# A change to a kernel

A Trainium2 kernel in raw Bass. Each change is traced through the code before it is run; then its result is given, and at the end why.

## The inputs

From the reference program:

~~~python
D_MODEL = 1024
BATCH = 1
SEQ = 1024
DEPTH = 1
DEC_BATCH = 8
DEC_SEQ = 8
PAST_LEN = 512
PAGE_SIZE = 128
HEAD_DIM = 64
N_MIXERS = 4
GROUP_W = D_MODEL // N_MIXERS
GROUP_HEADS = GROUP_W // HEAD_DIM
CHUNK = 128
Q_BLOCK = 128
CMP_LEN = 32
CMP_STRIDE = 16
CMP_HID = 128
SEL_LEN = 64
SEL_TOPK = 16
WINDOW = 512
CONV_W = 3
N_EXPERTS = 16
N_GROUPS = 4
EXP_PER_GROUP = N_EXPERTS // N_GROUPS
TOP_K = 2
D_EXPERT = D_MODEL // 4
FORGET_BIAS_INIT = 2.0
LN_EPS = 1e-5
SCALE = HEAD_DIM ** -0.5
NEG = -1e30
BIG = 1e30
DEEPNORM_ALPHA = (2 * DEPTH) ** 0.25
DEEPNORM_BETA = (8 * DEPTH) ** -0.25
SPLIT_SIZES = (GROUP_W, GROUP_W, GROUP_W, GROUP_W, GROUP_W, GROUP_HEADS, GROUP_W, 6 * HEAD_DIM, 3 * GROUP_HEADS, GROUP_W, GROUP_W, GROUP_W)
P_IN = sum(SPLIT_SIZES)
kernel_name = 'hybrid_gmlp_fox_nsa_conv_moe_step'
f32 = jnp.float32
~~~

The reference program's inputs, by name, type and shape:

~~~text
x_prompt: float32 [1, 1024, 1024]
x_sample: float32 [8, 8, 1024]
cache_fox_kv: float32 [1, 40, 128, 2, 4, 64]
cache_fox_logf: float32 [1, 40, 128, 4]
cache_nsa_kv: float32 [1, 40, 128, 4, 64]
state_nsa_win: float32 [1, 8, 512, 2, 64]
state_conv: float32 [1, 8, 2, 256]
page_table: int32 [8, 4]
w_in: float32 [1, 1024, 2704]
fox_b_f: float32 [1, 4]
gmlp_w_s: float32 [1, 4, 128, 128]
gmlp_b_s: float32 [1, 4, 128]
nsa_cmp_pe: float32 [1, 2, 32, 64]
nsa_cmp_w1: float32 [1, 2, 2048, 128]
nsa_cmp_w2: float32 [1, 2, 128, 64]
conv_w: float32 [1, 3, 256]
w_out: float32 [1, 1024, 1024]
ln_g: float32 [1, 2, 1024]
ln_b: float32 [1, 2, 1024]
w_router: float32 [1024, 16]
w_exp_gate: float32 [1, 16, 1024, 256]
w_exp_up: float32 [1, 16, 1024, 256]
w_exp_down: float32 [1, 16, 256, 1024]
~~~

## The kernel

This version passes the check below. Parts that the changes do not touch are left out, as marked.

~~~python
from contextlib import ExitStack
import concourse.bass as bass
from concourse import mybir
ALU = mybir.AluOpType
ACT = mybir.ActivationFunctionType
F32 = mybir.dt.float32
BF16 = mybir.dt.bfloat16
I32 = mybir.dt.int32
AX = mybir.AxisListType
P = 128
NEG = -1e30
LN_EPS = 1e-5
def build(nc, x_prompt, x_sample, cache_fox_kv, cache_fox_logf, cache_nsa_kv, state_nsa_win, state_conv,
# ... lines 14 to 17 left out
    SEQ, D = x_prompt.shape[1], x_prompt.shape[2]
# ... lines 19 to 21 left out
    KD = D // P
# ... lines 23 to 43 left out
    with ctx:
        def sb(name, shape, dt=F32):
            return ctx.enter_context(nc.sbuf_tensor(name, shape, dt))
        def sem(name):
            return ctx.enter_context(nc.semaphore(name))
        psum_all = ctx.enter_context(nc.psum_tensor("psum_all", [P, 8, 512], F32))
        psum = [psum_all[:, i, :] for i in range(8)]
        def banks(i, n):
            return psum_all[:, i:i + n, :].rearrange("p i n -> p (i n)")
        arena = sb("arena", [P, 46124])
        def at(off, *dims, part=P):
# ... lines 55 to 57 left out
            v = arena[0:part, off:off + n]
            names = " ".join(f"d{i}" for i in range(len(dims)))
            return v.rearrange(f"p ({names}) -> p {names}", **{f"d{i}": d for i, d in enumerate(dims)}) if len(dims) > 1 else v
        R_X = 0
        R_W = R_X + KD * TOK
# ... lines 63 to 65 left out
        R_UV = R_XR + 2 * D + 2 * 512
# ... lines 67 to 77 left out
        x_rows = at(R_XR, 2, D)
        xT = at(R_X, KD, TOK)
        w_buf = at(R_W, 2, KD * 512)
        uv = at(R_UV, TILES, 2 * GW)
        qk_rows = at(R_XR + 2 * D, 2, 2 * GW)
# ... lines 83 to 214 left out
        kcvc_T = at(R_X, 2, UNIT // 2, NU + 2)
# ... lines 216 to 225 left out
        fox_cache = at(R_X, 4 * NPG, 2 * GW)
# ... lines 227 to 241 left out
        o_m = at(R_NQ + D, 4, GW)
        o_nsa = at(R_NQ + D + 4 * GW, 2, DH)
        o_coef = at(R_NQ + D + 4 * GW + 2 * DH, 2, H)
# ... lines 245 to 297 left out
        ALPHA = 2 ** 0.25
        NE, F = w_router.shape[1], w_exp_gate.shape[3]
        EG = 4
        layer = at(R_W, TILES, D)
        R_WO = R_W + TILES * D
        wo = at(R_WO, KD, D)
        x1T = at(R_X, KD, TOK)
        x_res = at(R_NR, 2, D)
        mix_T = at(R_NR + 2 * D, 2, 2, P)
        ln_row = [at(R_NR + 2 * D + 4 * P, 2, D), at(R_WO + 2 * KD * F + F // P * D, 2, D)]
# ... lines 308 to 331 left out
        normed = sem("normed")
        x1_turned = sem("x1_turned")
        x1T_dve = sem("x1T_dve")
        x1T_act = sem("x1T_act")
        logits_done = sem("logits_done")
        rmax_ready = sem("rmax_ready")
        rexp_ready = sem("rexp_ready")
        TOP_K = 2
        MAX_SLOTS = (TOP_K * TOK + NE * (P - 1)) // P
        MIN_SLOTS = -(-TOP_K * TOK // P)
        NSL = MAX_SLOTS + 1
        x1_dram = nc.dram_tensor("x1_scratch", [TOK, D], F32, kind="Internal").ap()
        y_dram = nc.dram_tensor("slot_rows", [NSL, P, D], F32, kind="Internal").ap()
        slot_tok = sb("slot_tok", [P, NSL], I32)
        slot_gate = sb("slot_gate", [P, NSL])
        slot_of = sb("slot_of", [P, TOP_K * TILES], I32)
        T_UPTO, T_LAST = NSL, NSL + NE
        table = sb("table", [1, NSL + NE + 2], I32)
        free = [R_R1 + 3 * TILES + NE]
        def more(*dims):
            off = free[0]
            n = 1
            for d in dims:
                n *= d
            free[0] += n
            assert free[0] <= R_SK
            return at(off, *dims)
        no_rows = at(R_UV, D)
        no_rows_ready = sem("no_rows_ready")
        rest_cleared = sem("rest_cleared")
        lo_hot = at(R_UV, TOP_K * TILES, P)
        hot = more(TOP_K, TILES, NE)
        picked = more((TILES + 1) * NE // 2).bitcast(BF16).rearrange("p (t e) -> p t e", e=NE)
        ones_bf, tri_bf = more(P // 2).bitcast(BF16), more(P // 2).bitcast(BF16)
        pair_sums = more(TILES * EG, 6)
        le16 = more(NE, NE)
        le16_x = more(NE, NE)
        over = more(NE, TILES - 1)
        n_tiles, upto, alt16 = more(NE), more(NE), more(NE)
        pos16 = more(TILES, NE)
        pos_x = more(TOP_K * TILES, NE)
        pos, lo_pos, hi_cnt = [more(TOP_K * TILES) for _ in range(3)]
        ge_tile = more(TOP_K * TILES, NSL + 1)
        hi_hot = more(TOP_K * TILES, NSL)
        slot_vals = more(TOP_K * TILES, 2 * NSL)
        iota_f = more(P)
        iota_p = more(NSL + 1)
        tok_f = more(TILES)
        gate2 = more(TOP_K, TILES)
        e_cmp = more(NSL, NE - 1)[0:1]
        e_f = more(NSL + NE + 2)[0:1]
        N_EW = 3
        R_EW = [R_WO + i * KD * D for i in range(N_EW)]
        loads_of = [len(range(i, NE, N_EW)) for i in range(N_EW)]
        x_slot = at(R_X, D)
        xT_slot = at(R_X + 2 * D, KD, P)
# ... lines 388 to 393 stand in the diff
        EW_FIRST = [0, 16, 16]
        picked_ready = sem("picked_ready")
        ranked = sem("ranked")
        hots_ready = sem("hots_ready")
        slots_done = sem("slots_done")
        slots_ready = sem("slots_ready")
        x1_stored = sem("x1_stored")
        xs_in = sem("xs_in")
        tok_now = sb("tok_now", [P, 1], I32)
        tok_set = sem("tok_set")
        xs_turned = sem("xs_turned")
        xs_dve = sem("xs_dve")
        xs_act = sem("xs_act")
        hid_done = sem("hid_done")
        sil_ready = sem("sil_ready")
        h_ready = sem("h_ready")
        h_turned = sem("h_turned")
# ... lines 411 to 417 stand in the diff
        def last_tile(eng):
            return eng.value_load(table[0:1, T_LAST:T_LAST + 1], min_val=MIN_SLOTS - 1, max_val=MAX_SLOTS - 1)
        consts_ready = sem("consts_ready")
        x_loaded = [sem(f"x_loaded{i}") for i in range(2)]
        w_loaded = [sem(f"w_loaded{i}") for i in range(2)]
        w_half_loaded = sem("w_half_loaded")
        small_loaded = sem("small_loaded")
        turned = sem("turned")
        turn_copied = sem("turn_copied")
        proj_done = sem("proj_done")
        proj_copied = sem("proj_copied")
        dve_step = sem("dve_step")
        var_ready = sem("var_ready")
        lnv_ready = sem("lnv_ready")
        rstd_ready = sem("rstd_ready")
        v_ready = sem("v_ready")
        zg_done = sem("zg_done")
        zg_used = sem("zg_used")
        ws_turned = sem("ws_turned")
        ws_copied = sem("ws_copied")
        ws_masked = sem("ws_masked")
        z_used = sem("z_used")
        out_sem = sem("out_stored")
        outs_n = [0]
        GROUPS = [(A_U, 512), (B_Q, 512), (B_V, GW + H), (C_Q, GW), (C_KV, 6 * DH + 12)]
        LOADS = [[(c, w)] for c, w in GROUPS] + [[(D_H + f * P, P), (D_C + f * P, P), (D_B + f * P, P)]
                                                 for f in range(2)]
        NRG = len(GROUPS)
        N_ROWJ = NRG * TILES
        CHUNKS = [(0, 512), (512, 512), (SEQ, NS)]
        def w_view(g):
            n = sum(w for _, w in LOADS[g])
            return w_buf[:, g % 2, 0:KD * n].rearrange("p (k n) -> p k n", k=KD)
        def tok0(t):
            return t * P
        def halves(t, w):
            return [(0, 0, w)] if t < NT else [(0, 0, w // 2), (NS, w // 2, w - w // 2)]
        def w_last_use(g):
            return (g + 1) * TILES if g < NRG else N_ROWJ + 9 * (g - NRG + 1)
        k_stored = [sem(f"k_stored{i}") for i in range(2)]
        lf_past_in = sem("lf_past_in")
        def tail(sp):
            sp.wait_ge(k_stored[0], 16 * ((TILES + 1) // 2))
            sp.wait_ge(k_stored[1], 16 * (TILES // 2))
            sp.wait_ge(out_sem, 16 * outs_n[0])
            sp.wait_ge(conv_stored, 16 * 2 * (1 + NB))
        pool_step = sem("pool_step")
        ws_s_ready = sem("ws_s_ready")
        ws_loaded = sem("ws_loaded")
        def gate_rows(pe, t):
            n = rows_of[t]
            bank = psum[4 + t % 2]
            pe.wait_ge(v_ready, t + 1)
            if t == 0:
                pe.wait_ge(ws_masked, 1)
                pe.wait_ge(turn_copied, 2 * TILES - 1)
# ... lines 474 to 494 left out
        def copy_units(copy, src, u0):
            n = src.shape[-1] // UNIT
            for c in range(2):
                for odd in range(2):
                    ins = copy(kcvc_T[odd * DH:(odd + 1) * DH, c, :, u0:u0 + n],
                               src[c * DH:(c + 1) * DH, :].rearrange("p (u r o) -> p o r u", r=UNIT // 2, o=2)[:, odd])
            return ins
        def bank_units(copy, q):
            return copy_units(copy, psum[4 + q % 2], q * (512 // UNIT))
        def copy_keys(eng, copy, k):
# ... lines 505 to 508 left out
            return copy(KTs[0:rows, k % 4, :], psum[4 + k % 2][0:rows, :])
        act_step = sem("act_step")
        y_stored = sem("y_stored")
        def load_expert(sp, e, i):
            def src(w):
                return (w[0, e] if isinstance(e, int) else w[0, bass.ds(e, 1)].rearrange("o a b -> (o a) b")
# ... lines 515 to 518 left out
            sp.dma_start(at(R_EW[i] + KD * 2 * F, F // P, D), src(w_exp_down)).then_inc(ew_in[i], 16)
        block = ctx.enter_context(nc.Block())
        @block.sync
        def _(sp):
# ... lines 523 to 599 left out
            def load_pages(cache, dst, n, first, done):
                with sp.Fori(0, n // NPG) as i:
                    table = [sp.value_load(pages[0:1, bass.ds(i * NPG + (first + k), 1)], min_val=0, max_val=NPOOL - 1)
                             for k in range(NPG)]
                    for k, page in enumerate(table):
                        sp.dma_start(dst[:, bass.ds(i * NPG + k, 1), :], cache[bass.ds(page, 1)]).then_inc(done, 16)
# ... lines 606 to 667 left out
            sp.wait_ge(xs_in, 16)
            load_expert(sp, 2, 2)
            sp.wait_ge(no_rows_ready, 1)
            sp.wait_ge(down_done, 2)
            with sp.Fori(last_tile(sp) + 1, NSL) as t:
                sp.dma_start(y_dram[bass.ds(t, 1)].rearrange("s p d -> (s p) d"), no_rows[:]).then_inc(rest_cleared, 16)
            def next_expert(turn, i):
                done = sp.value_load(table[0:1, bass.ds(turn * N_EW + (T_UPTO + i), 1)], min_val=0, max_val=MAX_SLOTS)
                done, arrived = sp.to_reg(done + 1), sp.to_reg(turn * 48 + (48 + EW_FIRST[i]))
                sp.wait_ge(down_done, done)
                sp.wait_ge(ew_in[i], arrived)
                load_expert(sp, turn * N_EW + (N_EW + i), i)
            with sp.Fori(0, NE // N_EW - 1) as turn:
# ... lines 681 to 692 left out
        def _(pool):
# ... lines 694 to 714 left out
            pool.affine_select(out=causal_T[:], in_=zeros_bf[:], compare_op=ALU.is_ge, fill=NEG, base=0,
                               pattern=[[1, P]], channel_multiplier=-1).then_inc(split_consts, 1)
            pool.affine_select(out=far_T[:], in_=zeros_bf[:], compare_op=ALU.is_gt, fill=NEG, base=0,
                               pattern=[[-1, P]], channel_multiplier=1).then_inc(split_consts, 1)
            pool.memset(cmp_m[:], 0.0).then_inc(pool_step, 1)
            pool.memset(same[:], 1.0).then_inc(pool_step, 1)
            pool.memset(later[:], 1.0).then_inc(pool_step, 1)
            pool.memset(spread[:], 0.0).then_inc(pool_step, 1)
            pool.memset(lf_new[:], 1.0).then_inc(pool_step, 1)
            pool.wait_ge(pool_step, 9)
            pool.affine_select(out=cmp_m[:], in_=cmp_m[:], compare_op=ALU.is_ge, fill=NEG, base=1 - CMP_LEN,
                               pattern=[[P, NT], [-UNIT, NC_P]], channel_multiplier=1).then_inc(masks_ready, 1)
            pool.affine_select(out=any_cmp[:], in_=ones[:, 0:1], compare_op=ALU.is_ge, fill=0.0, base=1 - CMP_LEN,
                               pattern=[[0, 1]], channel_multiplier=1).then_inc(masks_ready, 1)
            pool.affine_select(out=later[:, PAST - P:PAST], in_=later[:, PAST - P:PAST], compare_op=ALU.is_gt, fill=0.0,
                               base=0, pattern=[[-1, P]], channel_multiplier=1).then_inc(masks_ready, 1)
            pool.affine_select(out=same[:], in_=same[:], compare_op=ALU.is_ge, fill=0.0, base=0,
                               pattern=[[-TN, NB], [-1, TN]], channel_multiplier=1).then_inc(masks_ready, 1)
            for g in range(2):
                base = -4 * TN * g
                pool.affine_select(out=spread[:, g, :], in_=spread[:, g, :], compare_op=ALU.not_equal, fill=1.0,
                                   base=base, pattern=[[-TN, 4], [0, H], [-1, TN]], channel_multiplier=1
                                   ).then_inc(masks_ready, 1)
                pool.affine_select(out=lf_new[:, g, :], in_=lf_new[:, g, :], compare_op=ALU.is_ge, fill=0.0,
                                   base=base, pattern=[[-TN, 4], [0, H], [0, TN]], channel_multiplier=1
                                   ).then_inc(masks_ready, 1)
            pool.wait_ge(masks_ready, 8)
            pool.affine_select(out=same[:], in_=same[:], compare_op=ALU.is_ge, fill=0.0, base=TN - 1,
                               pattern=[[TN, NB], [0, TN]], channel_multiplier=-1).then_inc(masks_ready, 1)
            for g in range(2):
                pool.affine_select(out=lf_new[:, g, :], in_=lf_new[:, g, :], compare_op=ALU.is_ge, fill=0.0,
                                   base=4 * TN * g, pattern=[[TN, 4], [0, H], [1, TN]], channel_multiplier=-1
                                   ).then_inc(masks_ready, 1)
            pool.iota(iota_i[:], pattern=[[1, P]], base=0, channel_multiplier=0).then_inc(masks_ready, 1)
            pool.iota(tok_i[:], pattern=[[P, TILES]], base=0, channel_multiplier=1).then_inc(masks_ready, 1)
            pool.wait_ge(ws_copied, 1)
            pool.affine_select(out=ws_T[:], in_=ws_T[:], compare_op=ALU.is_ge, fill=0.0, base=0,
                               pattern=[[0, H], [1, P]], channel_multiplier=-1).then_inc(ws_masked, 1)
            pool.memset(ws_s[:], 0.0).then_inc(pool_step, 1)
            pool.wait_ge(pool_step, 10)
            pool.wait_ge(ws_masked, 1)
            for b in range(NB):
                pool.dma_start(ws_s[TN * b:TN * b + TN, :, TN * b:TN * b + TN], ws_T[0:TN, :, 0:TN]
                               ).then_inc(ws_s_ready, 16)
            pool.wait_ge(z_used, 12)
            pool.wait_ge(conv_stored, 16 * 2 * (1 + NB))
            pool.memset(nsa_shift, 0.0).then_inc(rows_cleared, 1)
            def gather_x1(col, n):
                pool.tensor_copy(tok_now[:], slot_tok[:, col]).then_inc(tok_set, 1)
                pool.wait_ge(x1_stored, 16 * TILES)
                pool.wait_ge(tok_set, n)
                pool.indirect_dma_start(x_slot[:], None, x1_dram,
                                        bass.IndirectOffsetOnAxis(ap=tok_now[:], axis=0)).then_inc(xs_in, 16)
            pool.wait_ge(slots_ready, 1)
            gather_x1(slice(0, 1), 1)
            last = last_tile(pool)
            rest = pool.value_load(table[0:1, T_LAST + 1:T_LAST + 2], min_val=1, max_val=NSL - MIN_SLOTS)
# ... lines 772 to 777 stand in the diff
            for i in range(N_EW):
                pool.wait_ge(ew_in[i], 48 * loads_of[i] + EW_FIRST[i])
            pool.wait_ge(ys_stored, stored)
            pool.wait_ge(rest_cleared, cleared)
            rows = y_dram.rearrange("s p d -> (s p) d")
            for t in range(TILES):
                n = rows_of[t]
                for k in range(TOP_K):
                    c = k * TILES + t
                    pool.indirect_dma_start(y_pair[0:n, t, k, :], None, rows,
                                            bass.IndirectOffsetOnAxis(ap=slot_of[0:n, c:c + 1], axis=0)
                                            ).then_inc(yp_in[t], 16)
            for t in range(1, TILES, 2):
                n = rows_of[t]
                v = layer[0:n, t, :]
                pool.wait_ge(gained, t + 1)
                pool.tensor_tensor(v, v, ln_row[1][0:n, 1, :], ALU.add).then_inc(odd_normed, 1)
        @block.scalar
        def _(act):
            act.dma_start(ws_rows, gmlp_w_s[0].rearrange("h t s -> t h s")).then_inc(ws_loaded, 16)
            act.dma_start(bs[:, 0, :], gmlp_b_s[0].rearrange("h t -> t h"),
                          allow_slow_non_contiguous=True).then_inc(small_loaded, 16)
            for b in range(NB):
                act.dma_start(bs[TN * b:TN * b + TN, 1, :], gmlp_b_s[0, :, 0:TN].rearrange("h t -> t h"),
                              allow_slow_non_contiguous=True).then_inc(small_loaded, 16)
            act.dma_start(bias_f[:], fox_b_f[0].partition_broadcast(P)).then_inc(small_loaded, 16)
            for f in range(2):
                act.dma_start(cw[:, f, :], conv_w[0, :, f * P:(f + 1) * P].rearrange("j p -> p j"),
                              allow_slow_non_contiguous=True).then_inc(small_loaded, 16)
            for f in range(2):
                for b in range(NB):
                    act.dma_start(z_s[:, f, b, 0:2], state_conv[0, b, :, f * P:(f + 1) * P].rearrange("j p -> p j"),
                                  allow_slow_non_contiguous=True).then_inc(small_loaded, 16)
            for t in range(TILES):
                act.wait_ge(proj_done, t + 1)
                n = rows_of[t]
                for p0, c0, cn in halves(t, 2 * GW):
                    ins = nc.scalar.activation(uv[0:n, t, c0:c0 + cn], psum[t % 4][p0:p0 + n, 0:cn], ACT.Gelu_apprx_tanh)
                ins.then_inc(proj_copied, 1)
            act.wait_ge(var_ready, TILES + 1)
            nc.scalar.activation(ln_stat[:, :, :, 1], ln_stat[:, :, :, 1], ACT.Ln, bias=lnc[:, 0:1]).then_inc(lnv_ready, 1)
            act.wait_ge(lnv_ready, 1)
            nc.scalar.activation(ln_stat[:, :, :, 1], ln_stat[:, :, :, 1], ACT.Exp, scale=-0.5).then_inc(rstd_ready, 1)
            j = TILES
            for g in range(1, NRG):
                for t in range(TILES):
                    n, w = rows_of[t], GROUPS[g][1]
                    act.wait_ge(proj_done, j + 1)
                    if g == 1 and t >= 2:
                        act.wait_ge(turned, TILES + t - 1)
                        act.wait_ge(k_stored[t % 2], 16 * (t // 2))
                    if g == 1 and t < 2:
                        act.wait_ge(ws_turned, 1)
                    if g == 3:
                        act.wait_ge(turned, 2 * TILES + max(t - 1, 0))
                        if t < 2:
# ... lines 834 to 843 left out
                    if g == 3 and t < NT:
                        nc.scalar.copy(qk_rows[:, t % 2, :].rearrange("p (h b d) -> p h b d", h=H, b=2),
                                       ps[:, 0:GW].rearrange("p (h d) -> p h d", h=H).unsqueeze(2).to_broadcast([P, H, 2, DH])
                                       ).then_inc(proj_copied, 1)
                    else:
                        for p0, c0, cn in halves(t, w):
                            rows = min(cn, out.shape[-1] - c0)
                            ins = nc.scalar.copy(out[:, c0:c0 + rows], ps[p0:p0 + n, 0:rows])
                            if rows < cn:
                                ins = nc.scalar.copy(b_f[0:n, :, t], ps[p0:p0 + n, rows:cn])
# ... lines 854 to 865 left out
            for f in range(2):
                if f:
                    act.wait_ge(z_used, 3)
                for c, (c0, cn) in enumerate(CHUNKS):
                    act.wait_ge(proj_done, N_ROWJ + 9 * f + c + 1)
                    nc.scalar.copy(dh_T[c], psum[(N_ROWJ + 9 * f + c) % 4][:, 0:cn]).then_inc(proj_copied, 1)
# ... lines 872 to 877 left out
            def sum_exps(i):
                (k0, k1), n = stat_keys(i)
                act.wait_ge(st_max, i + 1)
                for x, (first, col) in enumerate(zip((k0, k1), stat_cols(i))):
                    S = banks(4 * (i % 2) + 2 * x, 2)[:, first * P:n * P]
# ... lines 883 to 892 left out
            def exp_work(u):
# ... lines 894 to 906 left out
                else:
                    w = 1024 if with_win(u) else 512
                    nc.scalar.activation(PW[:, u % 4].rearrange("p b n -> p (b n)")[:, 0:w],
                                         banks(2 * (u % 3), 2)[:, 0:w], ACT.Exp).then_inc(w_exp, 1)
            for u in range(N_WK):
                exp_work(u)
            for q in range(1, 2 + NB, 2):
                act.wait_ge(cc_turned, q + 1)
                bank_units(nc.scalar.copy, q).then_inc(cc_act, 1)
            act.wait_ge(comp_done, 2)
            act.wait_ge(conv_stored, 16 * 2 * (1 + NB))
            for c in range(2):
                ins = nc.scalar.copy(hid_bias[:, c:c + 1], psum[c][:, NU:NU + 1])
# ... lines 920 to 923 left out
                                     bias=hid_bias[:, c:c + 1]).then_inc(hid_ready, 1)
            act.wait_ge(cmp_proj, 1)
            nc.scalar.copy(cmpT_k[:, 0:NCB], psum[2][0:DH, 0:NCB])
            nc.scalar.copy(cmp_v_p[0:NC_P, :], psum[3][0:NC_P, 0:DH])
            nc.scalar.copy(cmp_v_s[0:NC_S], psum[4][0:NC_S, 0:NB * DH].rearrange("p (b d) -> p b d", b=NB)
                           ).then_inc(cmp_kv, 1)
            for qt in range(NT + 1):
                if qt < NT:
                    act.wait_ge(c_shifted, qt + 1)
                    v = P_buf[:, qt % 2, 0:H * NC_P]
                    nc.scalar.activation(v, v, ACT.Exp).then_inc(c_exp, 1)
                if qt >= 1:
                    act.wait_ge(c_turned, qt)
                    if qt >= 3:
                        act.wait_ge(c_out, qt - 2)
                    nc.scalar.copy(PT_buf[0:NC_P, (qt - 1) % 2, 0:512], psum[4 + (qt - 1) % 2][0:NC_P, :]
                                   ).then_inc(c_pt, 1)
            k = 0
            for u, (br, g) in enumerate(sjobs):
                while k < len(units) and units[k][0] == u:
                    if k % 2:
                        copy_keys(act, nc.scalar.copy, k).then_inc(kt_act, 1)
                    k += 1
                act.wait_ge(smax_ready, u + 1)
                if u >= 2:
                    act.wait_ge(sp_turned, u - 1)
                    act.wait_ge(so_done, u - 1)
                w = NC_S if br == "cmp" else SW
                nc.scalar.activation(Ps[:, u % 2, 0:w], banks(2 * (u % 2), 2)[:, 0:w], ACT.Exp,
                                     bias=s_stat[:, u % 2, 0:1], accum_out=s_stat[:, u % 2, 1:2]).then_inc(sp_ready, 1)
            steps = [1]
            def link(ins):
                steps[0] += 1
                ins.then_inc(act_step, 1)
                act.wait_ge(act_step, steps[0])
            def deviation(i, t):
                n, m = rows_of[t], TILES * i + t
                st = ln2_s[0:n, t, :] if i else ln_s[0:n, t % 2, :]
                act.wait_ge(mean_ready, m + 1)
                link(nc.scalar.activation(banks(2 * (m % 2), 2)[0:n, :], layer[0:n, t, :], ACT.Square, bias=st[:, 1:2],
                                          accum_out=st[:, 2:3]))
                nc.scalar.activation(st[:, 2:3], st[:, 2:3], ACT.Sqrt, bias=lnc[0:n, 0:1], scale=1.0 / D).then_inc(std_ready, 1)
            def after_turn(t):
                n = rows_of[t]
                act.wait_ge(x1_turned, t + 1)
                nc.scalar.copy(x1T[:, 0:4, tok0(t):tok0(t) + n],
                               psum[6][:].rearrange("p (k n) -> p k n", k=4)[:, :, 0:n]).then_inc(x1T_act, 1)
            act.wait_ge(ys_ready, 1)
            for t in range(TILES + 1):
                if t < TILES:
                    deviation(0, t)
                if t >= 1:
                    after_turn(t - 1)
            act.wait_ge(rmax_ready, 1)
            pv = probs[:].rearrange("p t e -> p (t e)")
            nc.scalar.activation(pv, pv, ACT.Exp).then_inc(rexp_ready, 1)
# ... lines 980 to 1001 stand in the diff
                    store_rows(t)
# ... lines 1003 to 1013 stand in the diff
                v = layer[0:n, t, :]
                act.wait_ge(scale_ready, t + 1)
                nc.scalar.activation(v, v, ACT.Identity, scale=ln2_s[0:n, t, 3:4], bias=ln2_s[0:n, t, 0:1]).then_inc(scaled, 1)
            for t in range(TILES + 1):
                if t < TILES:
                    deviation(1, t)
                if t >= 1:
                    scale(t - 1)
        @block.tensor
        def _(pe):
            def turn_x(t):
                n = rows_of[t]
                pe.wait_ge(x_loaded[t % 2], 16 * (t // 2 + 1))
                if t >= 2:
                    pe.wait_ge(turn_copied, t - 1)
                for k in range(KD):
                    ins = nc.tensor.transpose(psum[4 + 2 * (t % 2) + k // 4][:, (k % 4) * P:(k % 4) * P + n],
                                              x_rows[0:n, t % 2, k * P:(k + 1) * P], ident[0:n, 0:n])
                ins.then_inc(turned, 1)
            def project_rows(g, t):
                j = g * TILES + t
                n, w = rows_of[t], GROUPS[g][1]
                if (g, t) == (0, 0):
                    pe.wait_ge(w_half_loaded, 16)
                elif t == 0:
                    pe.wait_ge(w_loaded[g % 2], w_count(g))
                if g == 0:
                    pe.wait_ge(turn_copied, t + 1)
                if j >= 4:
                    pe.wait_ge(proj_copied, j - 3)
                wv = w_view(g)
                for k in range(KD):
                    if (g, t, k) == (0, 0, KD // 2):
                        pe.wait_ge(w_loaded[0], w_count(0))
                    for p0, c0, cn in halves(t, w):
                        ins = nc.tensor.matmul(psum[j % 4][p0:p0 + n, 0:cn], xT[:, k, tok0(t):tok0(t) + n],
                                               wv[:, k, c0:c0 + cn], start=(k == 0), stop=(k == KD - 1),
                                               tile_position=(0, p0) if t == NT else None, skip_group_check=(t == NT))
                ins.then_inc(proj_done, 1)
            def turn_rows(g, t):
                e = {1: 1, 3: 2, 4: 3}[g] * TILES + t
                n = rows_of[t]
                pe.wait_ge(proj_copied, g * TILES + t + 1)
                pe.wait_ge(turn_copied, e - 1)
                if e == 2 * TILES:
                    pe.wait_ge(zg_used, TILES)
                A, B = psum[4 + 2 * (e % 2)], psum[5 + 2 * (e % 2)]
                I = ident[0:n, 0:n]
                if g == 1:
                    for pair in range(2):
                        for bank, c in ((A, 0), (B, GW)):
                            ins = nc.tensor.transpose(bank[:, pair * P:pair * P + n],
                                                      qk_rows[0:n, t % 2, c + pair * P:c + (pair + 1) * P], I)
                elif g == 3:
                    for h in range(H):
                        q = qk_rows[0:n, t % 2, h * DH:(h + 1) * DH]
# ... lines 1070 to 1124 left out
            def stat_scores(i):
# ... lines 1126 to 1136 left out
                S = [banks(4 * (i % 2) + 2 * p, 2) for p in range(2)]
# ... lines 1138 to 1159 left out
            def work_scores(u):
# ... lines 1161 to 1169 left out
                some = range(2 if kind == "fox" or with_win(u) else 1)
                q0 = max(kt * P, c * 512)
                cn = (c + 1) * 512 - q0 if kind == "fox" else 512
                for p in some:
# ... lines 1174 to 1181 left out
                for p in some:
# ... lines 1183 to 1188 left out
            def work_out(u):
# ... lines 1190 to 1197 left out
                last = kt == last_key(u)
                if kind == "fox":
                    q0 = max(kt * P, c * 512)
                    for p in range(2):
                        v = fox_v[:, kt, (2 * hp + p) * DH:(2 * hp + p + 1) * DH]
                        ins = nc.tensor.matmul(O[half(p), q0 - c * 512:512], v, PW[:, u % 4, p, 0:(c + 1) * 512 - q0],
                                               start=(kt == 0), stop=last, skip_group_check=True, tile_position=(0, DH * p))
                else:
                    brs = range(2 if with_win(u) else 1)
                    for b in brs:
                        v = nsa_rows[:, kt, (3 + 2 * b) * DH:(4 + 2 * b) * DH]
                        ph = PW[:, u % 4, b, :].rearrange("k (i p q) -> k p i q", i=2, p=2)
                        for p in range(2):
                            ins = nc.tensor.matmul(O[half(p), 0:2 * P].rearrange("d (i q) -> d i q", i=2), v, ph[:, p],
                                                   start=(kt == 0 and b == 0), stop=(last and b == brs[-1]),
# ... lines 1213 to 1518 left out
            for j in range(TOP_K * TILES):
                ins = nc.tensor.matmul(psum[6][:, 0:2 * NSL], lo_hot[:, j, :], slot_vals[:, j, :],
                                       start=(j == 0), stop=(j == TOP_K * TILES - 1))
                if j == 0:
                    ins.then_inc(down_done, 1)
            ins.then_inc(slots_done, 1)
            def turn_slots(n_in):
                pe.wait_ge(xs_in, n_in)
                for k in range(KD):
                    ins = nc.tensor.transpose(psum[4 + k // 4][:, (k % 4) * P:(k % 4 + 1) * P],
                                              x_slot[:, k * P:(k + 1) * P], ident[:])
                    if k % 4 == 3:
                        ins.then_inc(xs_turned, 1)
            def weights_of(t):
                e = pe.value_load(table[0:1, bass.ds(t, 1)], min_val=0, max_val=NE - 1)
                return (e % N_EW) * (R_EW[1] - R_EW[0]) + R_EW[0], e
            def down(w_at, n):
                pe.wait_ge(hT_ready, n)
                if not isinstance(n, int) or n > 1:
                    pe.wait_ge(y_dve, n - 1)
                for half in range(2):
                    for f in range(F // P):
                        ins = nc.tensor.matmul(psum[2 + half][:], h_T[:, f, :],
                                               arena[:, bass.ds(w_at + (KD * 2 * F + f * D + half * 512), 512)],
                                               start=(f == 0), stop=(f == F // P - 1))
                ins.then_inc(down_done, 1)
            def slot_tile(t):
                w_at, e = weights_of(t)
                for i in range(N_EW):
                    pe.wait_ge(ew_in[i], ((e + (N_EW - i)) // N_EW) * 48 + EW_FIRST[i])
                pe.wait_ge(xs_dve, t + 1)
                pe.wait_ge(xs_act, t + 1)
                for k in range(KD):
                    ins = nc.tensor.matmul(psum[0][:], xT_slot[:, k, :], arena[:, bass.ds(w_at + k * 2 * F, 2 * F)],
                                           start=(k == 0), stop=(k == KD - 1))
                ins.then_inc(hid_done, 1)
                turn_slots(t * 16 + 32)
                if not isinstance(t, int) or t > 0:
                    down(weights_of(t - 1)[0], t)
                pe.wait_ge(h_ready, t + 1)
                for f in range(F // P):
                    ins = nc.tensor.transpose(psum[6][:, f * P:(f + 1) * P], h_row[:, f * P:(f + 1) * P], ident[:])
                ins.then_inc(h_turned, 1)
            pe.wait_ge(slots_ready, 1)
            last = last_tile(pe)
            turn_slots(16)
            slot_tile(0)
            with pe.Fori(1, last + 1) as t:
                slot_tile(t)
            down(weights_of(last)[0], last + 1)
        @block.vector
        def _(dve):
            steps = [0]
            def link(ins):
                steps[0] += 1
                ins.then_inc(dve_step, 1)
                dve.wait_ge(dve_step, steps[0])
# ... lines 1576 to 1945 left out
            for u, (br, g) in enumerate(sjobs):
# ... lines 1947 to 1960 left out
                nc.vector.tensor_reduce(s_stat[:, u % 2, 0:1], banks(2 * (u % 2), 2)[:, 0:w], AX.X, ALU.max, negate=True
# ... lines 1962 to 1970 left out
            def add_residual(t):
# ... lines 1972 to 1977 left out
                if t < NT:
                    link(nc.vector.scalar_tensor_tensor(out=layer[0:n, t, :], in0=x_res[0:n, t % 2, :], scalar=ALPHA,
                                                        in1=banks(2 * (t % 2), 2)[0:n, :], op0=ALU.mult, op1=ALU.add,
                                                        accum_out=st[:, 0:1]))
                else:
                    for i in range(2):
                        cols = slice(i * 512, (i + 1) * 512)
                        link(nc.vector.scalar_tensor_tensor(out=layer[0:n, t, cols], in0=x_res[0:n, t % 2, cols],
                                                            scalar=ALPHA, in1=psum[2 * (t % 2) + i][NS * i:NS * i + n, :],
                                                            op0=ALU.mult, op1=ALU.add, accum_out=st[:, i:i + 1]))
                    link(nc.vector.tensor_tensor(st[:, 0:1], st[:, 0:1], st[:, 1:2], ALU.add))
                nc.vector.tensor_scalar(st[:, 1:2], st[:, 0:1], -1.0 / D, None, ALU.mult).then_inc(mean_ready, 1)
# ... lines 1990 to 2073 left out
                    link(V.scalar_tensor_tensor(out=pm[:], in0=hot[:, 0], scalar=-4.0, in1=pm[:], op0=ALU.mult, op1=ALU.add))
            link(V.memset(hot[NS:P, :, NT, :], 0.0))
            V.tensor_tensor(picked[:, 0:TILES, :], hot[:, 0], hot[:, 1], ALU.add).then_inc(picked_ready, 1)
            link(V.tensor_tensor(r1[2][:], r1[0][:], r1[1][:], ALU.add))
            link(V.reciprocal(r1[2][:], r1[2][:]))
            link(V.tensor_tensor(gate2[:, 0], r1[0][:], r1[2][:], ALU.mult))
            link(V.tensor_tensor(gate2[:, 1], r1[1][:], r1[2][:], ALU.mult))
            CH2 = TOP_K * TILES
            dve.wait_ge(ranked, 1)
            counts = psum[5][:, TILES * NE:(TILES + 1) * NE]
            ranks = psum[5][:, 0:TILES * NE].rearrange("p (t e) -> p t e", e=NE)
            link(V.tensor_tensor(over[:], counts.unsqueeze(2).to_broadcast([P, NE, TILES - 1]),
                                 iota_p[:, 1:TILES].unsqueeze(1).to_broadcast([P, NE, TILES - 1]), ALU.is_gt))
            link(V.tensor_reduce(n_tiles[:], over[:], AX.X, ALU.add))
            link(V.tensor_scalar(n_tiles[:], n_tiles[:], 1.0, None, ALU.add))
            link(V.tensor_tensor(le16_x[:], le16[:], n_tiles[:].unsqueeze(1).to_broadcast([P, NE, NE]), ALU.mult))
            link(V.tensor_reduce(upto[:], le16_x[:], AX.X, ALU.add))
            link(V.tensor_tensor(n_tiles[:], upto[:], n_tiles[:], ALU.subtract))
            link(V.scalar_tensor_tensor(out=pos16[:], in0=n_tiles[:].unsqueeze(1).to_broadcast(full), scalar=float(P),
                                        in1=ranks, op0=ALU.mult, op1=ALU.add))
            link(V.tensor_tensor(pos_x[:].rearrange("p (k t) e -> p k t e", k=TOP_K), hot[:],
                                 pos16[:].unsqueeze(1).to_broadcast([P, TOP_K, TILES, NE]), ALU.mult))
            link(V.tensor_reduce(pos[:], pos_x[:], AX.X, ALU.add))
            link(V.tensor_tensor(ge_tile[:], pos[:].unsqueeze(2).to_broadcast([P, CH2, NSL + 1]),
                                 iota_p[:].unsqueeze(1).to_broadcast([P, CH2, NSL + 1]), ALU.is_gt))
            link(V.tensor_reduce(hi_cnt[:], ge_tile[:], AX.X, ALU.add))
            link(V.scalar_tensor_tensor(out=lo_pos[:], in0=hi_cnt[:], scalar=-float(P), in1=pos[:],
                                        op0=ALU.mult, op1=ALU.add))
            link(V.tensor_scalar(lo_pos[:], lo_pos[:], float(P - 1), None, ALU.add))
            link(V.tensor_tensor(lo_hot[:], lo_pos[:].unsqueeze(2).to_broadcast([P, CH2, P]),
                                 iota_f[:].unsqueeze(1).to_broadcast([P, CH2, P]), ALU.is_equal))
            link(V.tensor_tensor(hi_hot[:], ge_tile[:, :, 0:NSL], ge_tile[:, :, 1:NSL + 1], ALU.subtract))
            for k in range(TOP_K):
                kt = slice(k * TILES, (k + 1) * TILES)
                V.tensor_tensor(slot_vals[:, kt, 0:NSL], hi_hot[:, kt, :],
                                tok_f[:].unsqueeze(2).to_broadcast([P, TILES, NSL]), ALU.mult)
                ins = V.tensor_tensor(slot_vals[:, kt, NSL:2 * NSL], hi_hot[:, kt, :],
                                      gate2[:, k].unsqueeze(2).to_broadcast([P, TILES, NSL]), ALU.mult)
            ins.then_inc(hots_ready, 1)
            link(V.tensor_scalar(pos[:], pos[:], -1.0, None, ALU.add))
            link(V.tensor_copy(slot_of[:], pos[:]))
            link(V.tensor_tensor(e_cmp[:], upto[0:1, 0:NE - 1].unsqueeze(1).to_broadcast([1, NSL, NE - 1]),
                                 iota_f[0:1, 0:NSL].unsqueeze(2).to_broadcast([1, NSL, NE - 1]), ALU.is_le))
            link(V.tensor_reduce(e_f[:, 0:NSL], e_cmp[:], AX.X, ALU.add))
            link(V.tensor_copy(e_f[:, T_UPTO:T_UPTO + NE], upto[0:1, :]))
            for i, (a, b) in enumerate(((1.0, -1.0), (-1.0, float(NSL)))):
                link(V.tensor_scalar(e_f[:, T_LAST + i:T_LAST + i + 1], upto[0:1, NE - 1:NE], a, b, ALU.mult, ALU.add))
            link(V.tensor_copy(table[:], e_f[:]))
            dve.wait_ge(slots_done, 1)
            link(V.tensor_copy(slot_gate[:], psum[6][:, NSL:2 * NSL]))
            V.tensor_copy(slot_tok[:], psum[6][:, 0:NSL]).then_inc(slots_ready, 1)
            dve.wait_ge(slots_ready, 1)
            def copy_x(n_turned):
                dve.wait_ge(xs_turned, n_turned)
                V.tensor_copy(xT_slot[:, 0:4, :], psum[4][:].rearrange("p (k n) -> p k n", k=4)).then_inc(xs_dve, 1)
            def copy_rows(n, before):
# ... lines 2130 to 2137 stand in the diff
                copy_x(t * 2 + 3)
# ... lines 2139 to 2144 stand in the diff
            with dve.Fori(1, last) as before:
                slot_tile(before + 1, before)
            copy_rows(last + 1, last * 16)
            def add_rows(t):
                n = rows_of[t]
                st, v = ln2_s[0:n, t, :], layer[0:n, t, :]
# ... lines 2151 to 2159 stand in the diff
                st = ln2_s[0:rows_of[t], t, :]
                dve.wait_ge(std_ready, TILES + t + 1)
                dve.wait_ge(mean_ready, TILES + t + 1)
                link(V.reciprocal(st[:, 3:4], st[:, 2:3]))
                V.tensor_tensor(st[:, 0:1], st[:, 1:2], st[:, 3:4], ALU.mult).then_inc(scale_ready, 1)
            def gain(t):
                n = rows_of[t]
                v = layer[0:n, t, :]
                dve.wait_ge(scaled, t + 1)
                if t == 0:
                    dve.wait_ge(ln_in, 32)
                V.tensor_tensor(v, v, ln_row[1][0:n, 0, :], ALU.mult).then_inc(gained, 1)
                if t % 2 == 0:
                    dve.wait_ge(gained, t + 1)
                    V.tensor_tensor(v, v, ln_row[1][0:n, 1, :], ALU.add).then_inc(normed, 1)
            for t in range(TILES + 2):
                if t < TILES:
                    add_rows(t)
                if 1 <= t <= TILES:
                    scales(t - 1)
                if t >= 2:
                    gain(t - 2)
_INS = ['x_prompt', 'x_sample', 'cache_fox_kv', 'cache_fox_logf', 'cache_nsa_kv', 'state_nsa_win', 'state_conv',
        'page_table', 'w_in', 'fox_b_f', 'gmlp_w_s', 'gmlp_b_s', 'nsa_cmp_pe', 'nsa_cmp_w1', 'nsa_cmp_w2', 'conv_w',
        'w_out', 'ln_g', 'ln_b', 'w_router', 'w_exp_gate', 'w_exp_up', 'w_exp_down']
_OUTS = [(1, 1024, 1024), (8, 8, 1024), (1, 1, 1024, 2, 4, 64), (1, 8, 8, 2, 4, 64), (1, 1, 1024, 4), (1, 8, 8, 4),
         (1, 1, 1024, 4, 64), (1, 8, 8, 4, 64), (1, 1, 512, 2, 64), (1, 8, 512, 2, 64), (1, 1, 2, 256), (1, 8, 2, 256),
         (1, 8, 8, 4, 64)]
def kernel(**inputs):
    import numpy as np
    import concourse.bacc as bacc
    from concourse.bass_utils import run_bass_kernel_spmd as run
    nc = bacc.Bacc("TRN2", target_bir_lowering=False, num_devices=1)
    arrays, args = {}, []
    for name in _INS:
        a = np.ascontiguousarray(inputs[name])
        arrays[f"in_{name}"] = a
        args.append(nc.dram_tensor(f"in_{name}", a.shape, mybir.dt.from_np(a.dtype), kind="ExternalInput").ap())
    for i, shape in enumerate(_OUTS):
        args.append(nc.dram_tensor(f"out_{i}", shape, F32, kind="ExternalOutput").ap())
    build(nc, *args)
    r = run(nc, [arrays], core_ids=[0])
    return tuple(r.results[0][f"out_{i}"] for i in range(len(_OUTS)))
~~~

## The check

Each version is built for the chip and then run in the instruction-level simulator with its race detector on. The run must end, and the outputs must be finite and agree with the reference within bounds. A version can fail by a data race, a semaphore race, a deadlock, NaN or inf, wrong values, a read of memory that it has not written, or a refusal by the build. The simulator fills memory that was never written with NaN and refuses most reads of bytes that still belong to an earlier tile. The race detector takes semaphore waits and drains, with what follows from them, as order. Queue order serves between TensorE's matmuls and transposes, except in the row-tile case below; on another engine it does not order a compute instruction's write after an earlier compute instruction's read, whatever the distance. It also counts as data races, when nothing orders them, two engines on one PSUM bank and 32-partition quadrant, reads included; two matmuls from different row tiles of one tiling mode into one bank and quadrant; and two Pool instructions in which different Q7 cores both read or both write the same 16 partitions, the cores being counted from each operand's start partition. A wait on an engine's compute instruction covers its earlier compute instructions. Most reads of SBUF or PSUM bytes last written under another tensor's name are refused, padding included.

## Change 1, to the kernel above

~~~diff
--- before.py
+++ after.py
@@ -388,6 +388,10 @@
         y_slot = at(R_X + 4 * D, D)
         sil = at(R_X + 6 * D, F)
         h_row = at(R_X + 6 * D + F, F)
+        N_XG = 3
+        xg_ready = sem("xg_ready")
+        def x_gated(t):
+            return arena[:, bass.ds((t % N_XG) * (2 * D) + (R_X + D), D)]
         h_T = at(R_X + 6 * D + 2 * F, F // P, P)
         y_pair = at(R_EW[1], TILES, TOP_K, D)
         ew_in = [sem(f"ew_in{i}") for i in range(N_EW)]
@@ -411,7 +415,6 @@
         hT_ready = sem("hT_ready")
         down_done = sem("down_done")
         y_dve = sem("y_dve")
-        y_act = sem("y_act")
         ys_stored = sem("ys_stored")
         yp_in = [sem(f"yp_in{i}") for i in range(TILES)]
         odd_normed = sem("odd_normed")
@@ -772,6 +775,7 @@
             pool.memset(no_rows[:], 0.0).then_inc(no_rows_ready, 1)
             with pool.Fori(0, last + 1) as t:
                 pool.wait_ge(xs_turned, t * 2 + 2)
+                pool.wait_ge(xg_ready, t + 1)
                 gather_x1(bass.ds(t + 1, 1), pool.to_reg(t + 2))
             pool.wait_ge(xs_in, last * 16 + 32)
             stored, cleared = pool.to_reg(last * 16 + 16), pool.to_reg(rest * 16)
@@ -980,22 +984,14 @@
             def copy_x(n_turned):
                 act.wait_ge(xs_turned, n_turned)
                 nc.scalar.copy(xT_slot[:, 4:8, :], psum[5][:].rearrange("p (k n) -> p k n", k=4)).then_inc(xs_act, 1)
-            def copy_rows(n, before):
-                if not isinstance(before, int) or before > 0:
-                    act.wait_ge(ys_stored, before)
-                act.wait_ge(down_done, n + 1)
-                nc.scalar.copy(y_slot[:, 512:1024], psum[3][:]).then_inc(y_act, 1)
             def store_rows(n):
-                act.wait_ge(y_act, n)
                 act.wait_ge(y_dve, n)
                 act.dma_start(y_dram[bass.ds(n - 1, 1)].rearrange("s p d -> (s p) d"), y_slot[:]).then_inc(ys_stored, 16)
-            def slot_tile(t, before):
+            def slot_tile(t):
                 some = not isinstance(t, int) or t > 0
                 act.wait_ge(hid_done, t + 1)
                 nc.scalar.activation(sil[:], psum[0][:, 0:F], ACT.Silu).then_inc(sil_ready, 1)
                 copy_x(t * 2 + 4)
-                if some:
-                    copy_rows(t, before * 16)
                 act.wait_ge(h_turned, t + 1)
                 nc.scalar.copy(h_T[:].rearrange("p f n -> p (f n)"), psum[6][:, 0:F]).then_inc(hT_ready, 1)
                 if some:
@@ -1003,11 +999,9 @@
             act.wait_ge(slots_ready, 1)
             last = last_tile(act)
             copy_x(2)
-            slot_tile(0, -1)
-            slot_tile(1, 0)
-            with act.Fori(1, last) as before:
-                slot_tile(before + 1, before)
-            copy_rows(last + 1, last * 16)
+            slot_tile(0)
+            with act.Fori(1, last + 1) as t:
+                slot_tile(t)
             store_rows(last + 1)
             def scale(t):
                 n = rows_of[t]
@@ -2130,8 +2124,13 @@
                 if not isinstance(before, int) or before > 0:
                     dve.wait_ge(ys_stored, before)
                 dve.wait_ge(down_done, n + 1)
-                V.tensor_copy(y_slot[:, 0:512], psum[2][:]).then_inc(y_dve, 1)
+                V.tensor_tensor(y_slot[:], banks(2, 2), x_gated(n - 1), ALU.add).then_inc(y_dve, 1)
+            def gate_x1(t):
+                dve.wait_ge(xs_in, t * 16 + 16)
+                V.tensor_scalar(x_gated(t), x_slot[:], slot_gate[:, bass.ds(t, 1)], ALPHA, ALU.mult, ALU.mult
+                                ).then_inc(xg_ready, 1)
             def slot_tile(t, before):
+                gate_x1(t + 1)
                 dve.wait_ge(sil_ready, t + 1)
                 V.scalar_tensor_tensor(out=h_row[:], in0=psum[0][:, F:2 * F], scalar=slot_gate[:, bass.ds(t, 1)],
                                        in1=sil[:], op0=ALU.mult, op1=ALU.mult).then_inc(h_ready, 1)
@@ -2139,6 +2138,7 @@
                 if not isinstance(t, int) or t > 0:
                     copy_rows(t, before * 16)
             last = last_tile(dve)
+            gate_x1(0)
             copy_x(1)
             slot_tile(0, -1)
             slot_tile(1, 0)
@@ -2151,9 +2151,7 @@
                 dve.wait_ge(yp_in[t], 16 * TOP_K)
                 if t == 0:
                     dve.wait_ge(x1_stored, 16 * TILES)
-                link(V.scalar_tensor_tensor(out=v, in0=v, scalar=ALPHA, in1=y_pair[0:n, t, 0, :],
-                                            op0=ALU.mult, op1=ALU.add))
-                link(V.scalar_tensor_tensor(out=v, in0=v, scalar=1.0, in1=y_pair[0:n, t, 1, :],
+                link(V.scalar_tensor_tensor(out=v, in0=y_pair[0:n, t, 0, :], scalar=1.0, in1=y_pair[0:n, t, 1, :],
                                             op0=ALU.mult, op1=ALU.add, accum_out=st[:, 0:1]))
                 V.tensor_scalar(st[:, 1:2], st[:, 0:1], -1.0 / D, None, ALU.mult).then_inc(mean_ready, 1)
             def scales(t):
~~~

### Trace

1. The diff, hunk by hunk.
 - Hunk 1: adds `N_XG = 3`, `xg_ready`, and `x_gated(t)`, a ring in `arena` at R_X + D + (t % 3)·2D.
 - Hunk 2: drops `y_act`.
 - Hunk 3: Pool's gather loop gains `pool.wait_ge(xg_ready, t + 1)`.
 - Hunks 4 and 5: ACT loses `copy_rows` (bank 3 to the upper half of `y_slot`) with its waits on `ys_stored` and `down_done`; its tile loop becomes 0, then 1..last.
 - Hunk 6: DVE `copy_rows` adds banks 2 and 3 to `x_gated(n - 1)` into the whole of `y_slot`; `gate_x1(t)` is added at the head of `slot_tile`, for tile t + 1.
 - Hunk 7: `gate_x1(0)` before the first `copy_x`.
 - Hunk 8: `add_rows` sums the two gathered rows only.

2. Does the ring overlap its neighbours? D = 1024. `x_slot` is R_X+0..1024, and ring slot 0 is 1024..2048. `xT_slot` is 2048..3072 (8·128), slot 1 is 3072..4096, and `y_slot` is 4096..5120. Slot 2 is 5120..6144; `sil`, `h_row` and `h_T` start at 6144 and take 3·256. The end, 6912, is inside KD·TOK = 8704. No bytes overlap.

3. Are the values right? A slot row becomes gate·expert + ALPHA·gate·x1. `gate2` holds r1[0] and r1[1] times the reciprocal of their sum, so a token's two gates add to 1 and its two rows add to ALPHA·x1 plus the experts. The new `add_rows` is that sum. Unused slots have gate 0. The arithmetic holds.

4. Are the operands legal? `tensor_tensor` reads PSUM banks 2 and 3 as one fp32 input and SBUF as the other; the Trainium skill's PSUM page allows VectorE one tensor input from PSUM. `tensor_scalar` takes a [P,1] pointer and an immediate. `slot_gate` column t + 1 reaches last + 1 ≤ MAX_SLOTS = NSL − 1, in range.

5. Can the gather overwrite `x_slot` while DVE scales it? Gather t + 1 waits `xg_ready` ≥ t + 1, met by `gate_x1(t)`, and `xs_turned` ≥ 2t + 2, met by PE's transposes of tile t. Both readers are covered. At the end DVE runs `gate_x1(last + 1)` and waits for last·16 + 32, the count of last + 2 gathers. This pair closes.

6. Is there a cycle? Gather 1 needs `gate_x1(0)` and `xs_turned` 2, both reached after gather 0. In general `gate_x1(t + 1)` needs gather t + 1, which needs `gate_x1(t)` earlier on DVE and PE `slot_tile(t - 1)`'s transposes. Those need `xs_dve` ≥ t, from DVE `slot_tile(t - 2)`. ACT's `store_rows(t)` needs `y_dve` t, from `down(t)`, which needs `hT_ready` t, from ACT's previous trip. Every edge points backwards, so no deadlock appears.

7. Are banks 2 and 3 and `y_slot` safe without ACT's half? PE's `down(n)` waits `y_dve` ≥ n − 1, and that instruction now reads both banks. `copy_rows(n)` waits `down_done` ≥ n + 1; the slot matmuls supplied the first count. For `y_slot`, trip t waits `ys_stored` ≥ (t − 1)·16, so store t − 1 has ended, and that store itself followed `y_dve` t − 1. ACT's store waits `y_dve` ≥ n, which covers all 1024 columns.

8. Is each ring slot's read after its write ordered? `copy_rows(t)` reads `x_gated(t - 1)`, written in DVE trip t − 2. Before it, `gate_x1(t + 1)` waits for gather t + 1, issued after Pool saw `xg_ready` ≥ t + 1. That covers `gate_x1(t)` and everything earlier on DVE, the write of tile t − 1 included. Closed for middle trips; the final `copy_rows(last + 1)` reads tile last, covered by the wait for gather last + 1.

9. Is each ring slot's reuse ordered after its last read? With three slots, `gate_x1(3)` writes slot 0, which `gate_x1(0)` filled and `copy_rows(1)` reads. The DVE stream around it is:
 - `slot_tile(1, 0)`: `gate_x1(2)`, h_row, `copy_x(5)`, then `copy_rows(1)`, which reads slot 0 and increments `y_dve` to 1.
 - first Fori trip, `slot_tile(2, 1)`: `gate_x1(3)`, which waits `xs_in` ≥ 64 and writes slot 0.
 The two accesses are neighbouring DVE instructions. No wait on `y_dve` or another DVE count stands between them; only the `xs_in` wait does.

10. Does `xs_in` ≥ 64 imply that `copy_rows(1)` ended? Gather 3 runs in Pool trip t = 2, after `xg_ready` ≥ 3 and `xs_turned` ≥ 6. `xg_ready` 3 is `gate_x1(2)`, which stands before `copy_rows(1)` in DVE order, so it covers `copy_rows(0)`-era work at most. `xs_turned` 6 is `turn_slots(48)` in PE `slot_tile(1)`, issued before `down(..., 1)` of the same trip. `copy_rows(1)` needs that later `down` for `down_done` ≥ 2. So gather 3 can even land before `copy_rows(1)` starts.

11. Could a longer path carry it? PE `slot_tile(1)` waits `xs_dve` ≥ 2 and `xs_act` ≥ 2 before those transposes; both come from trip 0. The first `y_dve` ≥ 1 waits are ACT's `store_rows(1)`, after `h_T` of trip 1, and PE's `down(..., 2)` in trip 2, after its own transposes. Neither feeds gather 3. SP's expert loads wait on `down_done`, and no such count that PE passes before its trip-1 transposes includes `y_dve` 1.

12. A middle trip, t = 8: `copy_rows(7)` reads slot 6 % 3 = 0, then `gate_x1(9)` writes slot 0. Gather 9 follows `gate_x1(8)` and PE trip 7's transposes, both ahead of `copy_rows(7)` in their chains. At t = last (at least 16) the pattern is the same. The check does not let DVE queue order stand for a write after an earlier read, and the Trainium skill's VectorE page says a DRAIN gap is not a data-visibility fence. The pair stays unordered.

13. Are the `add_rows` removals harmful? `layer` is now only overwritten, after `x1_stored` ≥ 16·TILES at t = 0, so its outgoing store has ended. The remaining `link` precedes the reader of `st`. Nothing further is found.

14. Weighing: steps 9 to 12 give a read and a write of one ring slot on DVE that no semaphore orders, on every schedule and from the first Fori trip. Values would probably be right, since the ring is deep enough in program order. Forecast: the race detector reports a data race between `copy_rows(t - 1)` and `gate_x1(t + 1)` on `arena`.

Verdict before the run: it fails with a data race (chance of passing: 7 in 100).

### Result

The version failed with a data race.

~~~text
RaceCondition: Single-core race (core 0)
WRITE(arena) without proper synchronization with prior op READ(arena) which is DVE instruction #727, but this WRITE is only synchronized with DVE instructions through #724.
Prior Instruction I-6547 : DVE TensorTensor wait:S[down_done]>=2 out=[dt.float32@arena_set+4096:[[46124, 128], [1, 1024]]] in=[dt.float32@psum_all_set+1024:[[4096, 128], [1, 1024]], dt.float32@arena_set+1024:[[46124, 128], [1, 1024]]] op=AluOpType.add  update:S[y_dve]++1
Current Instruction I-6570 : DVE TensorScalarPtr out=[dt.float32@arena_set:R[DVE_tmp_6568][[46124, 128], [1, 1024]]] in=[dt.float32@arena_set:[[46124, 128], [1, 1024]], dt.float32@slot_gate_set:R[DVE_tmp_6573][[33, 128], [1, 1]], 1.189207115002721] op0=AluOpType.mult reverse0=False op1=AluOpType.mult reverse1=False apply_transpose=False is_tensor_scalar_addr=False is_scalar_tensor_tensor=False is_tensor_tensor_scan=False negate_second_output=False  update:S[xg_ready]++1
~~~

## Trying a fix

Step 9 found it: #727 is `copy_rows(1)`, reading ring slot 0 at arena+1024 and raising `y_dve`; I-6570 is `gate_x1(3)`, the first Fori trip's write, ordered only through #724. `gate_x1(t)` must wait for `copy_rows(t - 2)`, which is `y_dve` ≥ t - 2.

~~~diff
--- before.py
+++ after.py
@@ -2128,4 +2128,6 @@
             def gate_x1(t):
                 dve.wait_ge(xs_in, t * 16 + 16)
+                if not isinstance(t, int) or t >= N_XG:
+                    dve.wait_ge(y_dve, t - (N_XG - 1))
                 V.tensor_scalar(x_gated(t), x_slot[:], slot_gate[:, bass.ds(t, 1)], ALPHA, ALU.mult, ALU.mult
                                 ).then_inc(xg_ready, 1)
~~~

`gate_x1(t)` reuses the slot of tile t - 3, whose only reader is `copy_rows(t - 2)`, the instruction that raises `y_dve` to t - 2. It stands earlier on DVE, so the wait adds no cycle, and later increments follow the wait. Calls 0, 1 and 2 need none. The remaining risk is a second fault in later trips or in `add_rows`, which the early stop hid; the recount of the printed waits found none. Chance of passing: 86 in 100.

The patched version passed the check.

The run confirms that waiting for `y_dve` closes the reported pair, and that no second fault shows in the later trips or in `add_rows`; the patched version was not run on a chip. The wait cures the fault and keeps the whole change. It gives up any overlap between `copy_rows(t - 2)` and `gate_x1(t)`. A `y_dve` wait before Pool's gather is another possible place, untried.

## Why change 1 failed

The check's rule decides the case: queue order on DVE does not put a write after an earlier read, whatever the distance. Before the change DVE had no such ring in its tile loop. PE's refill of its PSUM input was held by `y_dve`, and the reuse of `y_slot` by `ys_stored`.

Whether a chip is harmed is unclear and not run. The Trainium skill's TensorE page calls DVE strict FIFO, but its VectorE page says an instruction that is not held starts earlier, and it reports measured stale reads after writes.

The trace in hindsight. The forecast was right by the real cause, and steps 9 and 10 decided it. One phrase in step 10 is false: "it covers `copy_rows(0)`-era work at most". No `copy_rows(0)` exists, because trip 0 skips it (`t > 0`); the coverage ends at `gate_x1(2)`. Step 11's remark on SP and step 13's on the outgoing store touch left-out lines. The pass of the patched version bears out steps 5 to 8 and 13 for the simulator. The trace named no second fault, and the run showed none.

To carry over. When a change adds a ring of buffers written and read on one engine other than TensorE, find for each reuse a path of semaphore waits or drains from the slot's last reader to the new write. A wait on a producer's count that is met before that reader runs does not give it, however deep the ring is in program order.
